# A change to a kernel

A Trainium2 kernel in raw Bass. Each change is traced through the code before it is run; then its result is given, and at the end why.

## The inputs

From the reference program:

~~~python
D_MODEL = 1024
BATCH = 1
SEQ = 256
DEPTH = 1
CHUNK = 64
N_PREV_CHUNKS = 8
HEAD_DIM = 64
N_HEADS_A = 8
REL_CLIP = 128
N_HEADS_B = 8
N_KV_B = 2
N_IDX_HEADS = 8
IDX_DIM = 64
TOPK_MAX = 256
Q_BLOCK = 128
ROPE_THETA = 500000.0
ROT_DIM = HEAD_DIM // 4
D_FF = 2816
EPS = 1e-6
WIDTH_A = N_HEADS_A * HEAD_DIM
WIDTH_B = N_HEADS_B * HEAD_DIM
WIDTH_KV_B = N_KV_B * HEAD_DIM
SPLIT_SIZES = (WIDTH_A, WIDTH_A, WIDTH_A,
               WIDTH_B, WIDTH_KV_B, WIDTH_KV_B,
               N_IDX_HEADS * IDX_DIM, IDX_DIM,
               N_IDX_HEADS,
               D_MODEL, D_MODEL)
D_IN = sum(SPLIT_SIZES)
DEPTH_2 = 4
N_MIXERS = 3
SB_HEADS = 16
SB_HEAD_DIM = D_MODEL // SB_HEADS
SB_Q_BLOCK = 128
CONV_WIDTH = 3
GLA_HEADS = 4
GLA_DK = D_MODEL // 2
GLA_DV = D_MODEL
GLA_DK_HEAD = GLA_DK // GLA_HEADS
GLA_DV_HEAD = GLA_DV // GLA_HEADS
GLA_GATE_RANK = 16
GLA_GATE_NORMALIZER = 16.0
GLA_CHUNK = 64
D_FF_2 = 4 * D_MODEL
RMS_EPS = 1e-6
_drawn_inputs = setup_inputs
def setup_inputs(seed=0):
    out = dict(first_inputs(seed))
    for name, value in second_inputs(seed + 1).items():
        if name != "x":
            out[name + "_2"] = value
    return out
def setup_inputs(seed=0):
    import zlib
    import numpy as np
    out = dict(_drawn_inputs(seed))
    spreads = {}
    factors = {'n3_g': 3.928, 'gla_b_gate_2': 3.127, 'gla_head_norm_2': 6.81}
    for name, (base, spread) in spreads.items():
        noise = np.random.default_rng([zlib.crc32(name.encode()), seed]).standard_normal(out[name].shape)
        drawn = base * np.exp(spread * noise) if base else spread * noise
        out[name] = __import__('jax').numpy.asarray(drawn.astype(out[name].dtype))
    for name, factor in factors.items():
        out[name] = (out[name] * factor).astype(out[name].dtype)
    return out
~~~

## The kernel

This version passes the check below. Parts that the changes do not touch are left out, as marked.

~~~python
from contextlib import ExitStack
import numpy as np
import concourse.bass as bass
from concourse import mybir
F32 = mybir.dt.float32
F32R = mybir.dt.float32r
I32 = mybir.dt.int32
SIGN = -2 ** 31
ALU = mybir.AluOpType
ACT = mybir.ActivationFunctionType
AX_X = mybir.AxisListType.X
P = 128
SEQ = 256
NT = SEQ // P
D = 1024
KT = D // P
# ... lines 17 to 43 left out
TURNED_KINDS = ("squared",)
def kind_is(stages, i, *kinds):
    return stages[i]["kind"] in kinds
def stage_list():
# ... lines 48 to 65 left out
    run = {k: 0 for k in ("part", "gain", "column", "y", "xt", "x", "acc", "lin", "tr", "job", "it", "sq", "gt", "chain",
                          "ht", "gw", "rows", "sb", "qk", "qka", "qkd", "rms", "var", "br")}
    for s in st:
        s.update({"n_" + k: v for k, v in run.items()})
        kind = s["kind"]
        if kind in QK_BANKS:
# ... lines 72 to 92 left out
        if kind in ("branch", "mix_gla"):
            run["y"] += 1
        if kind in ("mix_sb", "mix_conv"):
            run["xt"] += 1
        if kind in ("out", "gated", "squared"):
            run["acc"] += 1
        if kind in ("out", "branch"):
            run["part"] += 4
        if kind == "lin":
            run["lin"] += 2 * s["doubles"]
            run["job"] += 4 * s["doubles"]
            run["part"] += 4 * s["doubles"]
# ... lines 105 to 110 left out
        elif kind in ("gated", "squared"):
            iters, downs = (FF1_ITERS, 1) if kind == "gated" else (FF2_ITERS, 2)
            s["iters"], s["downs"] = iters, downs
            s["by_token"] = 2 if kind in TURNED_KINDS else iters
            run["it"] += s["by_token"]
            run["job"] += NT * iters
            run["gt" if kind == "gated" else "sq"] += NT * s["by_token"]
            run["gw" if kind == "gated" else "ht"] += (1 if kind == "gated" else NT) * (iters - s["by_token"])
            run["rows"] += kind in TURNED_KINDS
            run["part"] += (2 + downs) * iters
    for before, s in zip(st, st[1:]):
# ... lines 122 to 133 left out
def ffn_order(iters):
    order = [("up", i) for i in range(3)]
    for i in range(3, iters):
        order += [("down", i - 3), ("up", i)]
    return order + [("down", i) for i in range(iters - 3, iters)]
def ffn_parts(s):
    at, places = s["n_part"], {}
    for what, i in ffn_order(s["iters"]):
        n = 2 if what == "up" else s["downs"]
# ... lines 143 to 145 left out
def nth_job(j, t):
    return 1 + j + NT * t if j < 2 else NT * j + t + 1
def parts_freed(stages):
# ... lines 149 to 152 left out
    for s in stages:
        kind, n = s["kind"], s["n_part"]
        if kind in ("gated", "squared"):
            for (what, i), parts in ffn_parts(s).items():
                if what == "up":
                    by_use(parts[0])
                    freed[parts[1]] = ("job_done", s["n_job"] + nth_job(i, NT - 1))
                else:
                    for q in parts:
                        if (i, q) == (s["iters"] - 1, parts[-1]):
# ... lines 163 to 165 left out
        elif kind == "lin":
            for j in range(2 * s["doubles"]):
                by_use(n + 2 * j)
                freed[n + 2 * j + 1] = ("job_done", s["n_job"] + nth_job(j, NT - 1))
# ... lines 170 to 214 left out
def build(nc, x_in, w_parts, gains, first_in, const_in, suffix_in, bias_line, conv_w, gla_low, gla_up, gla_b, out):
    STAGES, TOTAL = stage_list()
    with ExitStack() as ctx:
# ... lines 218 to 228 left out
        hhi = sb("hhi", [P, NT, 8, P], F32R)
        hlo = sb("hlo", [P, NT, 8, P], F32R)
# ... lines 231 to 245 left out
        ps = ctx.enter_context(nc.psum_tensor("ps", [P, 8, BANK], F32))
        ident, gcol = first[:, 0:P], first[:, P:P + TOTAL["column"] * KT]
        Y = arena[:, 0:2048].rearrange("p (t d) -> p t d", t=NT)
        R = arena[:, 2048:3072].rearrange("p (t f) -> p t f", t=NT)
        H = [arena[:, 3072:4096].rearrange("p (t f) -> p t f", t=NT), arena[:, 0:1024].rearrange("p (t f) -> p t f", t=NT)]
# ... lines 251 to 263 left out
        OHI = hhi[:].rearrange("p t k n -> p (t k n)").rearrange("p (k n) -> p k n", k=KT)
        OLO = hlo[:].rearrange("p t k n -> p (t k n)").rearrange("p (k n) -> p k n", k=KT)
        SA = [arena[:, 4096 + 2 * SPAN * i:4096 + 2 * SPAN * (i + 1)].rearrange("p (h n) -> p h n", h=2) for i in range(3)]
        SZ = [proj[:, t, c:c + 2 * SPAN].rearrange("p (h n) -> p h n", h=2) for t in range(NT) for c in (3072, 3840)]
        SN_HI = [hhi[:].rearrange("p t k n -> p (t k n)")[:, 2 * SPAN * i:2 * SPAN * (i + 1)].rearrange("p (h n) -> p h n", h=2)
                 for i in range(2)]
        SN_LO = [hlo[:].rearrange("p t k n -> p (t k n)")[:, 2 * SPAN * i:2 * SPAN * (i + 1)].rearrange("p (h n) -> p h n", h=2)
# ... lines 271 to 286 left out
        WLOW = hhi[:, 0, 0:6, :].rearrange("p k n -> p (k n)").rearrange("p (k g n) -> p k g n", k=KT, g=3)
        WLOW_HI, WLOW_LO = WLOW[:, :, :, 0:16], WLOW[:, :, :, 16:32]
        WLOW_RAW = wlow[:].unsqueeze(2).to_broadcast([P, KT, 3, 16])
        WUP = hlo[0:96, 0, 0:4, :].rearrange("p k n -> p (k n)")
        LOW_SPLIT = hlo[0:96, 0, 4:6, :].rearrange("p k n -> p (k n)")
# ... lines 292 to 303 left out
        HHI_T = hhi[:].rearrange("p t k n -> p k t n")
        HLO_T = hlo[:].rearrange("p t k n -> p k t n")
# ... lines 306 to 341 left out
        ht_ready = sem("ht_ready")
# ... lines 343 to 350 left out
        hhi_ready = sem("hhi_ready")
        hlo_ready = sem("hlo_ready")
# ... lines 353 to 422 left out
        GAINS, PARTS = TOTAL["gain"], TOTAL["part"]
# ... lines 424 to 443 left out
        GLA_NORM = [s["norms"] for s in STAGES if s["kind"] == "mix_gla"][0]
        SPLITS = [0]
        for columns in COLUMNS:
            SPLITS.append(SPLITS[-1] + (1 if columns is None else PANELS))
        def split_count(n, kk):
            return SPLITS[n] + (1 if COLUMNS[n] is None else kk + 1)
        def wait_freed(eng, n):
            name, count = FREED[n]
            eng.wait_ge({"w_used": w_used, "job_done": job_done, "acc_ready": acc_ready, "br_ready": br_ready,
                         "br_tile": br_tile}[name], count)
        def acc_bank(s, t, c):
            return 2 * NT * (s["n_acc"] - 1) + 2 * t + c + 1
        def x_updates(s, t):
            return s["n_x"] + (t + 1) * s["updates"]
        def hidden_slots(s, i):
            kt = 2 * s["downs"]
# ... lines 460 to 465 stand in the diff
            return s["n_ht"] + 2 * (i - 2) + u + 1
        def gated_count(s, i):
            return s["n_gw"] + i - 1
        def turned_h(i, u):
            return H[i % 2][:, u, :].rearrange("p (k t n) -> p k t n", k=2, t=NT)
        def turned_banks(u, lower):
            return ps[:, 4 + 2 * u:6 + 2 * u, SEQ * lower:SEQ * (lower + 1)]
        class Steps:
            def __init__(self, eng, s):
                self.eng, self.s, self.n = eng, s, 0
            def mark(self, ins):
                self.n += 1
                ins.then_inc(self.s, 1)
            def wait(self):
                self.eng.wait_ge(self.s, self.n)
# ... lines 481 to 485 left out
        def _(sp):
# ... lines 487 to 516 left out
            for index, s in enumerate(STAGES):
# ... lines 518 to 527 left out
                elif kind == "store":
                    sp.wait_ge(x_half, s["n_x"] - s["last_updates"] * (NT - 1))
                    for t in range(NT):
                        for half in range(2):
                            cols = slice(half * BANK, (half + 1) * BANK)
# ... lines 533 to 537 left out
        def _(act):
# ... lines 539 to 543 left out
            def split_hi(n, kk):
# ... lines 545 to 548 left out
                if COLUMNS[n] is None:
                    nc.scalar.activation(whi[n % HIS][:], raw[n % LOS][:], ACT.Copy).then_inc(hi_ready, 1)
                else:
                    if n == 0 and kk % 2 == 0:
                        act.wait_ge(raw_in[0] if kk else half_in, 16)
                    cols = slice(kk * BANK, (kk + 1) * BANK)
                    nc.scalar.activation(whi[n % HIS][:, cols], raw[n % LOS][:, cols], ACT.Copy,
                                         scale=gcol[:, COLUMNS[n] + kk:COLUMNS[n] + kk + 1]).then_inc(hi_ready, 1)
            act.wait_ge(first_in_sem, 16)
            def hi_to(end, panels=0):
                while split[0] < PARTS and (split[0], split[1]) < (end, panels):
                    split_hi(split[0], split[1])
                    split[1] += 1
                    if COLUMNS[split[0]] is None or split[1] == PANELS:
                        split[0], split[1] = split[0] + 1, 0
            def root(st, c0, c1, var):
                act.wait_ge(var_ready, var + 1)
                step(nc.scalar.activation(st[:, 2, c0:c1], st[:, 1, c0:c1], ACT.Ln))
                nc.scalar.activation(st[:, 3, c0:c1], st[:, 2, c0:c1], ACT.Exp, scale=-0.5).then_inc(root_ready, 1)
            def ffn(s, gated):
                iters, kt, it0 = s["iters"], 2 * s["downs"], NT * s["n_it"]
                act0 = s["n_gt"] if gated else s["n_sq"]
# ... lines 571 to 577 stand in the diff
                    act.wait_ge(job_done, s["n_job"] + nth_job(i, t))
                    if i >= 1:
                        act.wait_ge(h_ready, it0 + nth_job(i - 1, t))
                    bank = up_bank(i, t)
                    if gated:
                        nc.scalar.activation(EG[:, t, :], ps[:, bank, 0:FF1_STEP], ACT.Exp,
                                             scale=stat[:, NEG_RS, ROW_NORM + t:ROW_NORM + t + 1]).then_inc(gexp_ready, 1)
                        if between is not None:
                            between(0)
                        act.wait_ge(gexp_ready, act0 + nth_job(i, t))
                        nc.scalar.activation(EG[:, t, :], EG[:, t, :], ACT.Ln, bias=1.0).then_inc(glog_ready, 1)
                        if between is not None:
                            between(1)
                        act.wait_ge(glog_ready, act0 + nth_job(i, t))
                        nc.scalar.activation(EG[:, t, :], EG[:, t, :], ACT.Exp, scale=-1.0).then_inc(sig_ready, 1)
                    else:
                        nc.scalar.activation(R[:, t, :], ps[:, bank, :], ACT.Relu,
                                             scale=stat[:, RS, ROW_NORM + t:ROW_NORM + t + 1]).then_inc(relu_ready, 1)
                        if between is not None:
                            between(0)
                            between(1)
                def turned_copy(i, u):
                    act.wait_ge(job_done, s["n_job"] + nth_job(i, u))
                    if i >= 3:
                        act.wait_ge(trelu_ready, turned_count(s, i - 1, u))
                    nc.scalar.activation(LOWER[u], turned_banks(u, 1), ACT.Copy).then_inc(tcopy_ready, 1)
                def turned_hidden_hi(i, u):
                    act.wait_ge(tsq_ready, turned_count(s, i, u))
                    wait_freed(act, place["down", i - 2][-1])
                    nc.scalar.activation(HHI_T[:, turned_slots(i, u), :, :], turned_h(i, u), ACT.Copy).then_inc(thi_ready, 1)
                first = s["n_part"]
                kind_turned = s["kind"] in TURNED_KINDS
                activate(0, 0)
                activate(1, 0)
                hi_to(first + 6)
                activate(0, 1)
                hi_to(first + (6 if gated else 8))
                activate(1, 1)
                if kind_turned:
                    act.wait_ge(row_ps, s["n_rows"] + 1)
                    nc.scalar.activation(ROW, ps[:, 3, 0:SEQ], ACT.Copy).then_inc(row_ready, 1)
                if kind_turned and not gated:
                    for i in range(2, iters):
                        after = place["down", i - 2][-1] + 1
                        if i == 2:
                            for j, t in ((0, 0), (0, 1), (1, 0)):
                                hidden_hi(j, t)
                            hi_to(after + 1)
                            hidden_hi(1, 1)
                        else:
                            hi_to(after + 1)
                            for u in range(2):
                                turned_hidden_hi(i - 1, u)
                        for u in range(2):
                            turned_copy(i, u)
                        hi_to(after + 4)
                    for u in range(2):
                        turned_hidden_hi(iters - 1, u)
                if kind_turned:
                    return
# ... lines 638 to 649 stand in the diff
            def lin(s):
                jobs, part0 = 2 * s["doubles"], s["n_part"]
                mix = s["woven"]
                tight = s["woven_kind"] in ("mix_ab", "mix_sb", "mix_gla")
                def evac(j, t):
                    act.wait_ge(norm_ready, s["norms"])
                    act.wait_ge(job_done, s["n_job"] + nth_job(j, t))
                    bank = lin_bank(2 if tight and j > 2 else j, t)
                    if job_width(mix, j) == SMALL:
                        pieces = ((C_KB, 0, 192), (C_KI + 64, 128, 64), (C_VB, 192, 136))
                    else:
                        pieces = ((j * BANK, 0, BANK),)
                    for column, at, width in pieces:
                        ins = nc.scalar.activation(proj[:, t, column:column + width], ps[:, bank, at:at + width], ACT.Copy,
                                                   scale=stat[:, RS, ROW_NORM + t:ROW_NORM + t + 1])
                    ins.then_inc(lin_evac if t == NT - 1 else lin_first, 1)
                if mix["kind"] == "mix_gla":
                    act.wait_ge(low_gained, 1)
                    nc.scalar.activation(WLOW_HI, WLOW_RAW, ACT.Copy).then_inc(wlow_hi_ready, 1)
                    nc.scalar.activation(WUP, wup[:], ACT.Copy).then_inc(wup_hi_ready, 1)
# ... lines 670 to 676 left out
            def turned_hi(s, t, half):
                b = 2 * t + half
                act.wait_ge(tr_ready, 4 * s["xt_tr"] + b + 1)
                nc.scalar.activation(xhi[:, 4 * half:4 * half + 4, t * P:(t + 1) * P],
                                     ps[:, b, :].rearrange("p (k n) -> p k n", k=4), ACT.Copy).then_inc(xhi_ready, 1)
            def squares(t, col):
                return nc.scalar.activation(JUNK[t], x[:, t, :], ACT.Square, scale=D ** -0.5, accum_out=stat[:, 0, col:col + 1])
            def bound(s, part):
                for t in range(NT):
                    if s["add"] == "rms":
                        c = slice(SUM_NORM + t, SUM_NORM + t + 1)
# ... lines 688 to 701 left out
                    if s["turn"]:
                        if t == 1 or s["add"] is not None:
                            hi_to(part + (4 if t == 1 else 3 if s["final"] else 2))
                        for half in range(2):
                            turned_hi(s, t, half)
                        if s["add"] is None:
                            hi_to(part + 2 + 2 * t)
# ... lines 709 to 711 left out
                        hi_to(part + (3 if t == 0 else 5))
                if s["turn"]:
                    root(stat, ROW_NORM, ROW_NORM + NT, s["n_var"] + (NT if s["final"] else 0))
                if s["add"] is None:
                    act.wait_ge(suffix_in_sem, 16)
                    nc.scalar.activation(suffix[:], SUFFIX_STAGE, ACT.Copy).then_inc(suffix_ready, 1)
            def copy_t(base, b, scale=1.0, dst=None):
                act.wait_ge(qk_tr, base + b + 1)
                d = dst if dst is not None else arena[:, b * BANK:(b + 1) * BANK]
                return nc.scalar.activation(d, ps[:, b % 4, :], ACT.Copy, scale=scale).then_inc(qk_act, 1)
            def ab_copy(b):
                act.wait_ge(qk_tr, b + 1)
                nc.scalar.activation(arena[:, b * BANK:(b + 1) * BANK], ps[:, AB_BANKS[b], :], ACT.Copy).then_inc(qk_act, 1)
# ... lines 725 to 740 left out
            def ab_turned(e):
                act.wait_ge(ptr_ready, e + 1)
                nc.scalar.activation(PAIR[e % 4], ps[:, 2:4, 0:SPAN], ACT.Copy).then_inc(pt_ready, 1)
            def ab_o_hi(e):
                act.wait_ge(pv_ready, e + 1)
                nc.scalar.activation(OHI[:, e, :], ps[:, 6 + e % 2, 0:SEQ], ACT.Copy).then_inc(o_hi_ready, 1)
# ... lines 747 to 846 left out
            def sb_copy(s, b):
                act.wait_ge(qk_tr, s["n_qk"] + b + 1)
                nc.scalar.activation(turned_tiles(b), ps[:, b % 2, :], ACT.Copy, scale=0.125 if b % 4 < 2 else 1.0
# ... lines 850 to 866 left out
            def sb_o_hi(s, b):
                act.wait_ge(sbpv_ready, 8 * s["n_sb"] + 2 * b + 2)
                nc.scalar.activation(xhi[:, 2 * b:2 * b + 2, :], ps[:, mixed_bank(b), :].rearrange("p (k n) -> p k n", k=2),
                                     ACT.Copy).then_inc(xhi_ready, 1)
# ... lines 871 to 919 left out
            def conv_copy(s, b):
                act.wait_ge(qk_tr, s["n_qk"] + b + 1)
                nc.scalar.activation(HT[:, 2 * b:2 * b + 2, 2:258], ps[:, b, :].rearrange("p (k n) -> p k n", k=2),
                                     ACT.Copy).then_inc(qk_act, 1)
            def conv_tap(s, pair):
                if pair % 2 == 0:
                    act.wait_ge(qk_act, s["n_qka"] + pair // 2 + 1)
                else:
                    act.wait_ge(qk_dve, s["n_qkd"] + pair // 2 + 1)
                for k in (2 * pair, 2 * pair + 1):
                    nc.scalar.activation(AC[:, k, :], HT[:, k, 0:256], ACT.Copy, scale=cw[:, k, 0:1]).then_inc(tap0_ready, 1)
            def conv_hi(b):
                act.wait_ge(conv_ready, b + 1)
                nc.scalar.activation(xhi[:, 2 * b:2 * b + 2, :], AC[:, 2 * b:2 * b + 2, :], ACT.Copy).then_inc(xhi_ready, 1)
# ... lines 934 to 976 left out
            def gla_keys_copy():
                act.wait_ge(kn_ps, 1)
                act.wait_ge(qk_scaled, 1)
                nc.scalar.activation(GKN, ps[:, 0, :], ACT.Copy).then_inc(kn_sb, 1)
# ... lines 981 to 997 left out
            def gla_lin(s, part0, evac):
                act.wait_ge(low_ready, 1)
                nc.scalar.activation(LOW_ROW, ps[0:96, 1, 0:SEQ], ACT.Copy)
                nc.scalar.activation(LOW, ps[0:96, 0, SEQ:2 * SEQ], ACT.Copy).then_inc(rms_row, 1)
                hi_to(part0 + 8, 1)
                act.wait_ge(low_scaled, 1)
                nc.scalar.activation(LOW_SPLIT, LOW, ACT.Copy).then_inc(low_hi_ready, 1)
# ... lines 1005 to 1062 left out
        def _(dve):
            step = Steps(dve, dve_step)
            split = [0, 0]
            def split_lo(n, kk):
                whole, hi, lo = raw[n % LOS], whi[n % HIS], wlo[n % LOS]
                dve.wait_ge(hi_ready, split_count(n, kk))
                if COLUMNS[n] is None:
                    nc.vector.tensor_tensor(lo[:], whole[:], hi[:].bitcast(F32), ALU.subtract).then_inc(lo_ready, 1)
                else:
                    cols = slice(kk * BANK, (kk + 1) * BANK)
                    nc.vector.scalar_tensor_tensor(out=lo[:, cols], in0=whole[:, cols],
                                                   scalar=gcol[:, COLUMNS[n] + kk:COLUMNS[n] + kk + 1],
                                                   in1=hi[:, cols].bitcast(F32), op0=ALU.mult, op1=ALU.subtract
# ... lines 1076 to 1094 left out
            def turned_lo_half(s, t, half):
                dve.wait_ge(xhi_ready, 4 * s["xt"] + 2 * t + half + 1)
                part = (slice(None), slice(4 * half, 4 * half + 4), slice(t * P, (t + 1) * P))
                nc.vector.tensor_tensor(xlo[part], ps[:, 2 * t + half, :].rearrange("p (k n) -> p k n", k=4),
                                        xhi[part].bitcast(F32), ALU.subtract).then_inc(xlo_ready, 1)
# ... lines 1100 to 1102 left out
            def bound(s, part):
                chain, q = s["n_chain"], s["n_gain"]
                def halves(update):
                    for half in range(2):
                        update(slice(half * BANK, (half + 1) * BANK), half).then_inc(x_half, 1)
                for t in range(NT):
# ... lines 1109 to 1120 left out
                    def gained(half):
                        cols = slice(half * BANK, (half + 1) * BANK)
                        return nc.vector.scalar_tensor_tensor(out=Y[:, t, cols], in0=ps[:, 2 * t + half, :], scalar=-0.5,
                                                              in1=gain[:, cols], op0=ALU.mult, op1=ALU.mult)
                    if s["add"] == "rms":
                        c = slice(SUM_NORM + t, SUM_NORM + t + 1)
# ... lines 1127 to 1155 left out
                    if s["turn"]:
                        if t == 1 or s["add"] is not None:
                            lo_to(part + (4 if t == 1 else 3 if s["final"] else 2))
                        turned_lo(s, t)
                        if t == 0:
                            lo_to(part + 3)
                if s["final"]:
                    dve.sem_inc(gain_used, 1)
                if s["turn"]:
                    c = slice(ROW_NORM, ROW_NORM + NT)
                    mean_square(stat, ROW_NORM, ROW_NORM + NT, chain)
                    lo_to(part + 5)
                    newton(stat, ROW_NORM, ROW_NORM + NT, chain)
                    nc.vector.tensor_scalar(stat[:, NEG_RS, c], stat[:, RS, c], -1.0, None, ALU.mult).then_inc(norm_ready, 1)
                if s["add"] is None:
                    dve.wait_ge(const_sem, 16)
                    dve.wait_ge(small_sem, 64)
                    c = (GLA_NORM - 1) * KT
                    nc.vector.tensor_tensor(wlow[:], wlow[:], gcol[:, c:c + KT].unsqueeze(2).to_broadcast([P, KT, 16]), ALU.mult
                                            ).then_inc(low_gained, 1)
            def ffn(s, gated):
                iters, kt, it0, gt0 = s["iters"], 2 * s["downs"], NT * s["n_it"], s["n_gt"]
                place = ffn_parts(s)
# ... lines 1179 to 1185 stand in the diff
                        return
                    bank, rs = up_bank(i, t), stat[:, RS, ROW_NORM + t:ROW_NORM + t + 1]
                    dve.wait_ge(sig_ready, gt0 + nth_job(i, t))
                    if i >= 2:
                        dve.wait_ge(ht_ready, it0 + NT * (i - 2) + t + 1)
                    step(nc.vector.scalar_tensor_tensor(out=R[:, t, 0:FF1_STEP], in0=ps[:, bank, 0:FF1_STEP], scalar=rs,
                                                        in1=EG[:, t, :], op0=ALU.mult, op1=ALU.mult))
                    nc.vector.scalar_tensor_tensor(out=H[i % 2][:, t, 0:FF1_STEP], in0=ps[:, bank, FF1_STEP:2 * FF1_STEP],
                                                   scalar=rs, in1=R[:, t, 0:FF1_STEP], op0=ALU.mult, op1=ALU.mult
                                                   ).then_inc(h_ready, 1)
                def turned_sum(i, u):
                    dve.wait_ge(tcopy_ready, turned_count(s, i, u))
                    nc.vector.tensor_tensor(LOWER[u], turned_banks(u, 0), LOWER[u], ALU.add).then_inc(tsum_ready, 1)
                def turned_relu(i, u):
                    dve.wait_ge(tsum_ready, turned_count(s, i, u))
                    if i == 2:
                        dve.wait_ge(row_ready, s["n_rows"] + 1)
                        dve.wait_ge(h_ready, it0 + nth_job(1, u))
# ... lines 1204 to 1208 left out
                def turned_hidden_lo(i, u):
                    dve.wait_ge(thi_ready, turned_count(s, i, u))
                    slots = turned_slots(i, u)
                    nc.vector.tensor_tensor(HLO_T[:, slots, :, :], turned_h(i, u), HHI_T[:, slots, :, :].bitcast(F32),
                                            ALU.subtract).then_inc(tlo_ready, 1)
                first = s["n_part"]
                kind_turned = s["kind"] in TURNED_KINDS
                if kind_turned and not gated:
                    lo_to(first + 8)
                    for i in range(2, iters):
                        after = place["down", i - 2][-1] + 1
                        if i == 2:
                            for j, t in ((0, 0), (0, 1), (1, 0)):
                                hidden_lo(j, t)
                            lo_to(after + 1)
                            hidden_lo(1, 1)
                        else:
                            lo_to(after + 1)
                            for u in range(2):
                                turned_hidden_lo(i - 1, u)
                        for u in range(2):
                            turned_sum(i, u)
                            turned_relu(i, u)
                        lo_to(after + 4)
                    for u in range(2):
                        turned_hidden_lo(iters - 1, u)
                    return
                gate(0, 0)
                gate(1, 0)
                lo_to(first + 6)
                gate(0, 1)
                lo_to(first + (6 if gated else 8))
                gate(1, 1)
# ... lines 1242 to 1255 stand in the diff
            def lin(s):
                jobs, part0 = 2 * s["doubles"], s["n_part"]
                mix = s["woven"]
                if mix["kind"] == "mix_gla":
                    dve.wait_ge(wlow_hi_ready, 1)
                    nc.vector.tensor_tensor(WLOW_LO, WLOW_RAW, WLOW_HI.bitcast(F32), ALU.subtract).then_inc(wlow_lo_ready, 1)
                    dve.wait_ge(wup_hi_ready, 1)
                    nc.vector.tensor_tensor(WUP[32:64, :], wup[32:64, :], WUP[32:64, :].bitcast(F32), ALU.subtract
                                            ).then_inc(wup_lo_ready, 1)
                lo_to(part0 + 8)
                {"mix_ab": ab_lin, "mix_sb": sb_lin, "mix_conv": conv_lin, "mix_gla": gla_lin}[mix["kind"]](mix, part0)
            def copy_t(base, b, scale=1.0, dst=None):
                dve.wait_ge(qk_tr, base + b + 1)
                d = dst if dst is not None else arena[:, b * BANK:(b + 1) * BANK]
                if scale == 1.0:
# ... lines 1271 to 1273 left out
            def mixed_lo(s, b, bank):
                dve.wait_ge(xhi_ready, 4 * s["n_xt"] + b + 1)
                nc.vector.tensor_tensor(xlo[:, 2 * b:2 * b + 2, :], ps[:, bank, :].rearrange("p (k n) -> p k n", k=2),
                                        xhi[:, 2 * b:2 * b + 2, :].bitcast(F32), ALU.subtract).then_inc(xlo_ready, 1)
# ... lines 1278 to 1309 left out
            def ab_mask():
                step.wait()
                step(nc.vector.tensor_scalar(MSK, IXS, TAKEN, 1.0, ALU.is_equal, ALU.subtract))
                step(nc.vector.tensor_scalar(MSK, MSK, -FAR, None, ALU.mult))
            def ab_biased(e):
# ... lines 1315 to 1319 left out
                if e < 4:
                    bias = BIAS[:, 2 * e:2 * e + 2, :]
                    nc.vector.scalar_tensor_tensor(out=PAIR[e % 4][:, :, 0:256], in0=ps[:, 0:2, 0:256], scalar=-0.125,
                                                   in1=bias[:, :, 255::-1], op0=ALU.mult, op1=ALU.subtract)
                    nc.vector.scalar_tensor_tensor(out=PAIR[e % 4][:, :, 256:384], in0=ps[:, 0:2, 256:384], scalar=-0.125,
                                                   in1=bias[:, :, 127::-1], op0=ALU.mult, op1=ALU.subtract).then_inc(biased, 1)
                else:
                    nc.vector.scalar_tensor_tensor(out=PAIR[e % 4], in0=ps[:, 0:2, 0:SPAN], scalar=-0.125,
                                                   in1=MSK.unsqueeze(1).to_broadcast([P, 2, SPAN]), op0=ALU.mult, op1=ALU.subtract
# ... lines 1329 to 1336 left out
            def ab_o_lo(e):
                dve.wait_ge(o_hi_ready, e + 1)
                nc.vector.tensor_tensor(OLO[:, e, :], ps[:, 6 + e % 2, 0:SEQ], OHI[:, e, :].bitcast(F32), ALU.subtract
# ... lines 1340 to 1351 left out
            def branch_sum(t, half):
                step.wait()
                cols = slice(half * BANK, (half + 1) * BANK)
# ... lines 1355 to 1465 left out
            def sb_low(s, p):
                dve.wait_ge(nhi_ready, 8 * s["n_sb"] + p + 1)
                nc.vector.tensor_tensor(SN_LO[p % 2], SA[p % 3], SN_HI[p % 2].bitcast(F32), ALU.subtract).then_inc(nlo_ready, 1)
            def sb_arg(s, p):
                dve.wait_ge(sum_done, 8 * s["n_sb"] + p + 1)
                nc.vector.tensor_tensor(SZ[p % 4], SZ[p % 4], sums(p), ALU.subtract).then_inc(arg_ready, 1)
# ... lines 1472 to 1527 left out
            def conv_taps(pair):
                for tap in (1, 2):
                    for k in (2 * pair, 2 * pair + 1):
# ... lines 1531 to 1542 left out
            def conv_lo(s, b):
                dve.wait_ge(xhi_ready, 4 * s["n_xt"] + b + 1)
                nc.vector.tensor_tensor(xlo[:, 2 * b:2 * b + 2, :], AC[:, 2 * b:2 * b + 2, :],
                                        xhi[:, 2 * b:2 * b + 2, :].bitcast(F32), ALU.subtract).then_inc(xlo_ready, 1)
            def conv_lin(s, part0):
# ... lines 1548 to 1552 left out
                for pair in range(2):
                    conv_taps(pair)
# ... lines 1555 to 1571 left out
            def gla_decays():
                dve.wait_ge(gl_ready, 1)
                step(nc.vector.scalar_tensor_tensor(out=GC, in0=GC, scalar=0.0, in1=GL, op0=ALU.min, op1=ALU.subtract))
# ... lines 1575 to 1578 left out
                nc.vector.tensor_tensor(K_SLOTS[:, :, 2:4, :], last[:, :, 1:3, :].to_broadcast([P, 4, 2, 64]), CHUNKS[:, :, 1:3, :],
                                        ALU.subtract)
                step(nc.vector.tensor_tensor(K_SLOTS[:, :, 0, :], last[:, :, 0, :].to_broadcast([P, 4, 64]), CHUNKS[:, :, 0, :],
                                             ALU.subtract))
# ... lines 1583 to 1585 left out
                nc.vector.tensor_tensor(GQX.rearrange("p (b n) -> p b n", n=16), c16, c16[:, :, 7:8].to_broadcast([P, 64, 16]),
                                        ALU.subtract).then_inc(gdiff_ready, 1)
            def gla_key_decays(a):
                w = 16 * (a + 1)
                c64 = GL.rearrange("p (c n) -> p c n", n=64)
                nc.vector.tensor_tensor(GK[a].rearrange("p (c n) -> p c n", n=w), c64[:, :, 16 * a + 7:16 * a + 8].to_broadcast([P, 16, w]),
                                        c64[:, :, 0:w], ALU.subtract).then_inc(gdiff_ready, 1)
# ... lines 1593 to 1614 left out
            def gla_swished(s, t, half):
# ... lines 1616 to 1620 left out
                cols = slice(half * BANK, (half + 1) * BANK)
                nc.vector.tensor_tensor(Y[:, t, cols], Y[:, t, cols], swish_half(t, half)[0], ALU.mult).then_inc(y_ready, 1)
            def gla_lin(s, part0):
# ... lines 1624 to 1627 left out
                nc.vector.tensor_tensor(LOW_SPLIT[64:96, :], LOW[64:96, :], LOW_SPLIT[64:96, :].bitcast(F32), ALU.subtract
# ... lines 1629 to 1700 left out
        def _(pool):
# ... lines 1702 to 1707 left out
            def squared(s):
                it0 = NT * s["n_it"]
                for i, t in ((0, 0), (1, 0), (0, 1), (1, 1)):
                    pool.wait_ge(relu_ready, s["n_sq"] + nth_job(i, t))
                    nc.gpsimd.tensor_tensor(H[i % 2][:, t, :], R[:, t, :], R[:, t, :], ALU.mult).then_inc(h_ready, 1)
                for i in range(2, FF2_ITERS):
                    for u in range(2):
                        pool.wait_ge(trelu_ready, turned_count(s, i, u))
                        if i < 4:
                            pool.wait_ge(ht_ready, it0 + NT * (i - 2) + u + 1)
                        else:
                            pool.wait_ge(tlo_ready, turned_count(s, i - 2, u))
                        nc.gpsimd.tensor_tensor(H[i % 2][:, u, :], R[:, u, :], R[:, u, :], ALU.mult).then_inc(tsq_ready, 1)
# ... lines 1721 to 1762 left out
            for s in STAGES:
# ... lines 1764 to 1770 left out
                elif kind == "mix_conv":
                    for half in range(2):
                        cols = slice(half * BANK, (half + 1) * BANK)
# ... lines 1774 to 1780 left out
        def _(pe):
            pe.wait_ge(first_in_sem, 16)
            def keep_clock(bank, n):
                for _ in range(n):
                    nc.tensor.transpose(ps[:, bank, SPAN:SPAN + P], ident, ident)
            def split_mm(out_ap, a_hi, a_lo, n, panel, first, last, width=BANK):
                wh = whi[n % HIS][:, panel * BANK:panel * BANK + width]
                wl = wlo[n % LOS][:, panel * BANK:panel * BANK + width]
# ... lines 1789 to 1795 left out
            def job(t, bank, parts, before=None, width=BANK):
                for j, n in enumerate(parts):
                    for kk in range(PANELS):
# ... lines 1799 to 1803 left out
                        ins = split_mm(ps[:, bank, 0:width], xhi[:, k, t * P:(t + 1) * P], xlo[:, k, t * P:(t + 1) * P],
                                       n, kk, k == 0, k == KT - 1, width)
# ... lines 1806 to 1808 left out
            def counted_job(t, bank, parts, before=None, width=BANK):
                job(t, bank, parts, before, width).then_inc(job_done, 1)
# ... lines 1811 to 1830 left out
            def ffn(s, gated):
                iters, downs, it0 = s["iters"], s["downs"], NT * s["n_it"]
                kt = 2 * downs
                place = ffn_parts(s)
                act_ready, act0 = (h_ready, it0) if gated else (relu_ready, s["n_sq"])
                def up(i, t):
                    last_one = 0 if i == 2 else i - 1
                    pe.wait_ge(act_ready, act0 + nth_job(last_one, t))
                    counted_job(t, up_bank(i, t), place["up", i])
                kind_turned = s["kind"] in TURNED_KINDS
                def rows_of_scales():
                    pe.wait_ge(norm_ready, s["norms"])
                    for t in range(NT):
                        ins = nc.tensor.transpose(ps[:, 3, t * P:(t + 1) * P],
                                                  stat[:, RS, ROW_NORM + t:ROW_NORM + t + 1].to_broadcast([P, P]), ident)
                    ins.then_inc(row_ps, 1)
                def up_turned(i, j, u):
                    n = place["up", i][j]
                    if j == 0 and i == 2:
                        for t in range(NT):
                            pe.wait_ge(act_ready, act0 + nth_job(u, t))
                    elif j == 0:
                        pe.wait_ge(tsum_ready, turned_count(s, i - 1, u))
                    for kk in range(PANELS):
# ... lines 1855 to 1857 left out
                        for m in (2 * u, 2 * u + 1):
                            cols = slice(kk * BANK + m * P, kk * BANK + (m + 1) * P)
                            nc.tensor.matmul(ps[:, 4 + m, :], whi[n % HIS][:, cols], xs[:, k, :, :].rearrange("p h n -> p (h n)"),
                                             start=(k == 0), stop=False)
                            ins = nc.tensor.matmul(ps[:, 4 + m, 0:SEQ], wlo[n % LOS][:, cols], xhi[:, k, :], start=False,
                                                   stop=(k == KT - 1))
                    if j == 1:
                        ins.then_inc(job_done, 1)
                    elif u == 1:
                        ins.then_inc(w_used, 1)
                def hidden_ready(i, t):
                    if not kind_turned or i < 2:
                        pe.wait_ge(hlo_ready, it0 + NT * i + t + 1)
                    else:
                        pe.wait_ge(tlo_ready, turned_count(s, i, 1))
                def turn_hidden(i, t):
                    pe.wait_ge(h_ready, it0 + nth_job(i, t))
# ... lines 1875 to 1886 stand in the diff
                    last = i == iters - 1 and j == downs - 1 and kk == 1
                    ins = split_mm(ps[:, 2 * t + c, :], hhi[:, t, k, :], hlo[:, t, k, :], place["down", i][j],
                                   2 * kk + c, first, last)
                    if last:
                        ins.then_inc(acc_ready, 1)
                    return ins
                def down_rows(i, j, kk, t, first):
                    for c in range(2):
                        ins = down_block(i, j, kk, t, c, first)
                    return ins
                def down(i):
                    if i == 0 and kind_turned:
                        hidden_ready(1, NT - 1)
                    else:
                        hidden_ready(i, NT - 1)
                    for j, n in enumerate(place["down", i]):
# ... lines 1903 to 1907 left out
                def down_tile(t, tail, after):
                    for i in tail:
                        hidden_ready(i, t)
                        for j, n in enumerate(place["down", i]):
                            weights(n)
                            if nxt is None and t == NT - 1 and (i, j) == (iters - 1, downs - 1):
# ... lines 1914 to 1917 left out
                            for kk in range(2):
                                ins = down_rows(i, j, kk, t, False)
                                if t == NT - 1 and kk == 1 and (i, j) != (iters - 1, downs - 1):
# ... lines 1921 to 1924 left out
                tail = [iters - 3, iters - 2, iters - 1] if gated else [iters - 2, iters - 1]
                if kind_turned:
                    rows_of_scales()
                    for i in range(2, iters):
                        if i == 2:
                            for j in range(2):
                                up_turned(2, j, 0)
                            for h, t in ((0, 0), (0, 1), (1, 0)):
                                turn_hidden(h, t)
                            up_turned(2, 0, 1)
                            turn_hidden(1, 1)
                            up_turned(2, 1, 1)
                        else:
                            for j in range(2):
                                for u in range(2):
                                    up_turned(i, j, u)
                        if i - 2 not in tail:
# ... lines 1942 to 1953 stand in the diff
                turn_at = {places[1]: 0, places[3]: 1}
                x_at = None
                if nxt is not None:
                    low = 4 if nxt["final"] else 2 if gated else 4
                    x_at = places[low]
                def after_tile0(i, j, kk):
                    if not kind_turned and (i, j, kk) in turn_at:
                        turn_hidden(iters - 1, turn_at[i, j, kk])
                def after_tile1(i, j, kk):
                    if (i, j, kk) == x_at:
                        for half in range(2):
                            turn_half(nxt, 0, half)
                down_tile(0, tail, after_tile0)
                down_tile(1, tail, after_tile1)
            def lin(s):
                base, part0, jobs = s["n_lin"], s["n_part"], 2 * s["doubles"]
# ... lines 1970 to 1983 left out
            def turn_half(s, t, half):
# ... lines 1985 to 1991 left out
                for k in range(4):
                    f = (4 * half + k) * P
                    ins = nc.tensor.transpose(ps[:, 2 * t + half, k * P:(k + 1) * P], source[:, t, f:f + P], ident)
# ... lines 1995 to 2054 left out
            def ab_turn(s, b):
# ... lines 2056 to 2064 left out
                for i in range(2):
                    c = 256 * b + P * i if b < 5 else C_QA + 256 * (b - 5) + P * i
                    for t in range(NT):
                        ins = nc.tensor.transpose(ps[:, AB_BANKS[b], i * 256 + t * P:i * 256 + (t + 1) * P], proj[:, t, c:c + P], ident)
                ins.then_inc(qk_tr, 1)
            def ab_products(q, k, b):
                for r in range(2):
                    qt, kt = tile_of(q)[64 * r:64 * r + 64, :], tile_of(k)[64 * r:64 * r + 64, :]
                    nc.tensor.matmul(ps[:, b + r, 0:256], qt[:, P:2 * P], kt, start=True, stop=True)
                for r in range(2):
                    qt, kt = tile_of(q)[64 * r:64 * r + 64, :], tile_of(k)[64 * r:64 * r + 64, :]
                    ins = nc.tensor.matmul(ps[:, b + r, 256:384], qt[:, 0:P], kt[:, 0:P], start=True, stop=True)
# ... lines 2077 to 2093 left out
            def ab_weights_turn(e):
                pe.wait_ge(p_ready, e + 1)
                pe.wait_ge(*((ix_relu, 4) if e == 0 else (pt_ready, e)))
                for r in range(2):
                    nc.tensor.transpose(ps[:, 2 + r, 0:128], PAIR[e % 4][:, r, 256:384], ident)
                    nc.tensor.transpose(ps[:, 2 + r, 128:256], PAIR[e % 4][:, r, 0:128], ident)
                    ins = nc.tensor.transpose(ps[:, 2 + r, 256:384], PAIR[e % 4][:, r, 128:256], ident)
# ... lines 2101 to 2196 left out
            def sb_turn(s, b):
# ... lines 2198 to 2203 left out
                for i in range(2):
                    c = (512, 1024, 1536, 2048)[b // 2] + 256 * (b % 2) + P * i
                    for t in range(NT):
                        ins = nc.tensor.transpose(ps[:, b % 2, i * 256 + t * P:i * 256 + (t + 1) * P], proj[:, t, c:c + P], ident)
# ... lines 2208 to 2334 left out
            def conv_turn(s, b):
                pe.wait_ge(conv_in, NT * (b // 2 + 1))
                for i in range(2):
                    for t in range(NT):
                        c = 256 * b + P * i
                        ins = nc.tensor.transpose(ps[:, b, i * 256 + t * P:i * 256 + (t + 1) * P], proj[:, t, c:c + P], ident)
                ins.then_inc(qk_tr, 1)
            def conv_gate_turn(s, b):
                pe.wait_ge(lin_evac, s["n_lin"] - 1 + b // 2)
                for i in range(2):
                    for t in range(NT):
                        c = 2 * D + 256 * b + P * i
                        ins = nc.tensor.transpose(ps[:, B_BANKS[b], i * 256 + t * P:i * 256 + (t + 1) * P], proj[:, t, c:c + P], ident)
# ... lines 2348 to 2390 left out
            def gla_low(s):
# ... lines 2392 to 2396 left out
                for t in range(NT):
                    ins = nc.tensor.transpose(ps[0:96, 1, t * P:(t + 1) * P],
                                              stat[:, RS, ROW_NORM + t:ROW_NORM + t + 1].to_broadcast([P, 96]), ident)
# ... lines 2400 to 2408 left out
            def gla_turn(s, b):
# ... lines 2410 to 2412 left out
                for i in range(2):
                    c = 256 * b + P * i
                    for t in range(NT):
                        ins = nc.tensor.transpose(ps[:, b, i * 256 + t * P:i * 256 + (t + 1) * P], proj[:, t, c:c + P], ident)
# ... lines 2417 to 2424 left out
            def gla_keys_turn(s):
                pe.wait_ge(qk_act, s["n_qka"] + 1)
                for h in range(4):
                    ins = nc.tensor.transpose(ps[:, 0, h * P:(h + 1) * P], GKS[:, h * 256 + 64:h * 256 + 192], ident)
# ... lines 2429 to 2559 left out
        both = np.concatenate([gate.reshape(D, FF1_ITERS, 1, FF1_STEP), up.reshape(D, FF1_ITERS, 1, FF1_STEP)], 2)
# ... lines 2561 to 2608 left out
~~~

## The check

Each version is built for the chip and then run in the instruction-level simulator with its race detector on. The run must end, and the outputs must be finite and agree with the reference within bounds. A version can fail by a data race, a semaphore race, a deadlock, NaN or inf, wrong values, a read of memory that it has not written, or a refusal by the build. The simulator fills memory that was never written with NaN and refuses most reads of bytes that still belong to an earlier tile.

## Change 1, to the kernel above

~~~diff
--- before.py
+++ after.py
@@ -460,6 +460,10 @@
             return slice(kt * (i % (8 // kt)), kt * (i % (8 // kt)) + kt)
         def hidden_bank(s, i, t):
             return 2 * i + t if s["kind"] in TURNED_KINDS else 6 + t
+        def hidden_columns(s, i):
+            width = 2 * s["downs"] * P
+            at = 0 if s["kind"] in TURNED_KINDS else width * (i % 2)
+            return slice(at, at + width)
         def turned_slots(i, u):
             return slice(4 * (i % 2) + 2 * u, 4 * (i % 2) + 2 * u + 2)
         def turned_count(s, i, u):
@@ -571,7 +575,7 @@
                 place = ffn_parts(s)
                 def hidden_hi(i, t):
                     act.wait_ge(ht_ready, it0 + NT * i + t + 1)
-                    nc.scalar.activation(hhi[:, t, hidden_slots(s, i), :], ps[:, hidden_bank(s, i, t), 0:kt * P].rearrange("p (k n) -> p k n", k=kt),
+                    nc.scalar.activation(hhi[:, t, hidden_slots(s, i), :], ps[:, hidden_bank(s, i, t), hidden_columns(s, i)].rearrange("p (k n) -> p k n", k=kt),
                                          ACT.Copy).then_inc(hhi_ready, 1)
                 def activate(i, t, between=None):
                     act.wait_ge(norm_ready, s["norms"])
@@ -638,12 +642,12 @@
                 for i in range(2, iters):
                     after = place["down", i - 2][-1] + 1
                     hi_to(after + (0 if gated and i == 2 else 2 if gated else 1))
-                    activate(i, 0, lambda t: hidden_hi(0 if i == 2 else i - 1, t))
+                    def pair_hi(n):
+                        for t in range(NT):
+                            hidden_hi(i - 2 + n, t)
+                    activate(i, 0, pair_hi if i % 2 == 0 else None)
                     hi_to(after + (3 if gated else 2))
                     activate(i, 1)
-                    if i == 2:
-                        for t in range(NT):
-                            hidden_hi(1, t)
                     hi_to(after + 4)
                 for t in range(NT):
                     hidden_hi(iters - 1, t)
@@ -1179,7 +1183,7 @@
                 def hidden_lo(i, t):
                     dve.wait_ge(hhi_ready, it0 + NT * i + t + 1)
                     part = (slice(None), t, hidden_slots(s, i), slice(None))
-                    nc.vector.tensor_tensor(hlo[part], ps[:, hidden_bank(s, i, t), 0:kt * P].rearrange("p (k n) -> p k n", k=kt),
+                    nc.vector.tensor_tensor(hlo[part], ps[:, hidden_bank(s, i, t), hidden_columns(s, i)].rearrange("p (k n) -> p k n", k=kt),
                                             hhi[part].bitcast(F32), ALU.subtract).then_inc(hlo_ready, 1)
                 def gate(i, t):
                     if not gated:
@@ -1242,14 +1246,13 @@
                 for i in range(2, iters):
                     after = place["down", i - 2][-1] + 1
                     lo_to(after + (0 if gated and i == 2 else 2 if gated else 1))
-                    for t in range(NT):
-                        hidden_lo(0 if i == 2 else i - 1, t)
+                    if i % 2 == 0:
+                        for pair in (i - 2, i - 1):
+                            for t in range(NT):
+                                hidden_lo(pair, t)
                     gate(i, 0)
                     lo_to(after + (3 if gated else 2))
                     gate(i, 1)
-                    if i == 2:
-                        for t in range(NT):
-                            hidden_lo(1, t)
                     lo_to(after + 4)
                 for t in range(NT):
                     hidden_lo(iters - 1, t)
@@ -1875,12 +1878,14 @@
                     if kind_turned:
                         if (i, t) == (1, 1):
                             pe.wait_ge(row_ready, s["n_rows"] + 1)
-                    elif i == 0:
+                    elif i < 2:
                         pe.wait_ge(act_ready, act0 + nth_job(1, t))
                     else:
-                        pe.wait_ge(hlo_ready, it0 + NT * (i - 1) + t + 1)
+                        pe.wait_ge(hlo_ready, it0 + NT * (i - 2) + t + 1)
+                    at = hidden_columns(s, i).start
                     for k in range(kt):
-                        ins = nc.tensor.transpose(ps[:, hidden_bank(s, i, t), k * P:(k + 1) * P], H[i % 2][:, t, k * P:(k + 1) * P], ident)
+                        ins = nc.tensor.transpose(ps[:, hidden_bank(s, i, t), at + k * P:at + (k + 1) * P],
+                                                  H[i % 2][:, t, k * P:(k + 1) * P], ident)
                     ins.then_inc(ht_ready, 1)
                 def down_block(i, j, kk, t, c, first):
                     k = hidden_slots(s, i).start + 2 * j + kk
@@ -1942,12 +1947,11 @@
                             down(i - 2)
                 for i in range(2, s["by_token"]):
                     up(i, 0)
-                    for t in range(NT):
-                        turn_hidden(0 if i == 2 else i - 1, t)
+                    if i % 2 == 0:
+                        for pair in (i - 2, i - 1):
+                            for t in range(NT):
+                                turn_hidden(pair, t)
                     up(i, 1)
-                    if i == 2:
-                        for t in range(NT):
-                            turn_hidden(1, t)
                     if i - 2 not in tail:
                         down(i - 2)
                 places = [(i, j, kk) for i in tail for j in range(downs) for kk in range(2)]
~~~

### Trace

1. The hunks, in order.
   - `hidden_columns` is new: a column range in a PSUM bank, 0 for squared, `width * (i % 2)` for gated.
   - ACT `hidden_hi` reads `ps` through it.
   - The ACT loop in gated stages runs two iterations' `hidden_hi` at even `i`, inside `activate(i, 0, pair_hi)`.
   - DVE `hidden_lo` reads through `hidden_columns`.
   - The DVE loop runs four `hidden_lo` at even `i`, before `gate(i, 0)`.
   - PE `turn_hidden` has new waits (`i < 2` on `act_ready`, else `hlo_ready` for `i - 2`) and a column offset `at`.
   - The PE loop turns `i-2` and `i-1` at even `i`, between `up(i, 0)` and `up(i, 1)`.

2. Shapes. Gated has `downs` = 1, so `kt` = 2 and `width` = 256. Columns are 0:256 for even i and 256:512 for odd i, inside the 512-column bank. Both parities of one t live in bank `6 + t`. Squared has `kt` = 4, width 512, at = 0, so it is unchanged, with separate banks 0 to 3. The operands are the same PSUM reads and fp32 transposes as before, so they stay legal.

3. Counts. D_FF = 2816 and two FF1_STEP halves fill a 512-column bank, giving FF1_STEP = 256 and 11 iterations. Loop i = 2..10. PE turns: i=2 gives 0,1; i=4 gives 2,3; i=6 gives 4,5; i=8 gives 6,7; i=10 gives 8,9; then `after_tile0` turns 10. ACT and DVE take the same order (0,0),(0,1),(1,0),(1,1),(2,0)..., and `hidden_hi(10)` and `hidden_lo(10)` come after the loop. `ht_ready` is raised as 2i+t+1 in that order, which is what the waits expect. No tile is missed or done twice.

4. Does `pair_hi` bind the wrong `i`? It is called inside the same trip's `activate`, at `between(0)` and `between(1)`, so n = 0 gives i-2 and n = 1 gives i-1. At odd i, None is tested by `if between is not None`. Closed.

5. Does H get overwritten before it is turned? `gate(4, 0)` writes H[0] and waits `ht_ready >= it0 + 2*2 + 0 + 1 = it0+5`, which is turn (2,0). `gate(3, 0)` waits it0+3, turn (1,0), done at i=2. `gate(5, 0)` waits it0+7, turn (3,0), done at i=4. Closed by that wait.

6. Could the engines deadlock at i=4? PE: `up(4, 0)` waits on `h_ready` of (3,0), produced in trip 3. Turn (2,0) waits `hlo_ready >= it0+1`, and turn (3,1) waits it0+4 and `h_ready` nth_job(3,1)=8; all come from earlier trips. ACT then finishes its exp and does `hidden_hi(2, t)` on `ht_ready` it0+5 and 6, then `hidden_hi(3, t)` on 7 and 8. DVE follows on `hhi_ready`, then `gate(4, 0)` on `sig_ready`. `down(2)` waits for `hidden_lo(2,1)`, count it0+6, reached in this trip. No circle there.

7. At i=4, `down(i-2)` now needs ACT to pass `hi_to(after + 2)` in the same trip. That call splits at most both parts of up(5). A circle would need a split slot held by down(2), two numbers back from up(5)[1], so a ring of only two. HIS and LOS are defined in lines left out. `hi_to(first + 6)` runs before `activate(0, 1)`, with several early parts live, which fits deeper rings; no printed line shows a circle.

8. Are the hhi/hlo slots free? `hidden_slots` is two wide, i % 4. At i=6, turns 4 and 5 reuse slots of 0 and 1, whose downs ran in trips 2 and 3. PE matmuls complete in program order (the Trainium skill, "TensorE: Matmul & The Clock Gate"), so the `ht_ready` of turn 4 implies down(0) and down(1) are done. At i=10, turns 8,9 follow down(7). Turn 10 takes slot 2 after down(6). Closed.

9. Are the same columns reused safely? Turn (2,0) overwrites bank 6, 0:256, last read by `hidden_lo(0, 0)`. The wait `it0 + NT * (i - 2) + t + 1` gives it0+1, exactly that instruction. Turn (3,0) waits it0+3, `hidden_lo(1, 0)`. Turn (10,0) waits it0+17, `hidden_lo(8, 0)`. By bytes, reuse is ordered. For i < 2 the wait on `act_ready` nth_job(1, t) is for `gate(1, t)`; `up_bank` itself is left out, but the old turn of 0 used that same release.

10. Who else is in the bank? Trip i=2, PE: turn (0,0) writes bank 6 cols 0:256 and raises `ht_ready` to it0+1; turn (0,1) writes bank 7; turn (1,0) writes bank 6 cols 256:512. Its waits are `h_ready >= it0+2` twice. Neither involves `hhi_ready` or `hlo_ready`.
    ACT: `hidden_hi(0, 0)` waits only `ht_ready >= it0+1`, then reads bank 6 cols 0:256. Nothing places that read before or after turn (1,0).
    The removed code had `turn_hidden(1, 0)` wait `hlo_ready >= it0+1`, so both ACT and DVE had left bank 6 first. That wait went.

11. Do disjoint columns save it? The Trainium skill, "PSUM — Partial Sum Buffer", says that two engines on one bank and the same 32-partition quadrant collide even at disjoint columns, and that guarding must be by bank and quadrant, not address. Both accesses span all 128 partitions. So the unordered pair is a bank conflict.

12. Does it recur? At i=4, turn (3,0) waits it0+3, from trip 2, while ACT may read bank 6 for `hidden_hi(2, 0)` and DVE for `hidden_lo(2, 0)`. DVE `hidden_lo(2, 0)` waits `hhi_ready >= it0+5`; ACT `hidden_hi(3, 0)` waits `ht_ready >= it0+7`; both read bank 6 with nothing between them, and reads against reads collide too. In the tail, turn (10,0) waits only for `hidden_lo(8, 0)`, while tile 9's copies may still read bank 6.

13. Could transposes damage the neighbour's data? They clear written bits, not data, and nothing accumulates in banks 6 and 7 while they run. Values stay correct if timing is lucky.

14. Weighing. Counts, slots, H buffers and byte reuse all close, so wrong values or a hang are not indicated. What stays open is PE writing one half of bank `6 + t` while ACT or DVE reads the other half, in every even trip of each gated stage. The remaining doubt is whether the detector judges by bank or only by bytes. The forecast is a data race in the form of a PSUM bank conflict, first at turn (1,0) against `hidden_hi(0, 0)`.

Verdict before the run: it fails with a data race (chance of passing: 17 in 100).

### Result

The version failed with a data race.

~~~text
PsumBankConflict: PSUM bank conflict (core 0): Activation READ(ps) and the earlier PE WRITE(ps) both use PSUM bank 6, partitions 0-31, and nothing orders them: the earlier instruction is PE instruction #151 and engine Activation is only synchronized with PE instructions through #147.
Prior Instruction I-8748 :  PE Matmult out=[dt.float32@ps_set+3456:[[4096, 128], [1, 128]]] in=[dt.float32@first_set:[[216, 128], [1, 128]], dt.float32@arena_set+128:[[6656, 128], [1, 128]]] start_tensor_calc=True stop_tensor_calc=True is_transpose=True tile_size=(128, 128) tile_position=(0, 0)  update:S[ht_ready]++1
Current Instruction I-769 : ACT Activation wait:S[ht_ready]>=1 out=[dt.float32r@hhi_set:[[2048, 128], [1, 256]]] in=[dt.float32@ps_set+3072:[[4096, 128], [1, 256]], 0, 1, 0] func=ActivationFunctionType.Copy  update:S[hhi_ready]++1
~~~

## Trying a fix

Steps 10 to 12 found this. PE instruction #151 is the write at 3456, bank 6's second half, turn (1, 0); I-769 waits only for `ht_ready` 1, synchronized through #147. Each bank must pass whole from PE to ACT to DVE and back, at all three waits.

~~~diff
--- before.py
+++ after.py
@@ -465,4 +465,6 @@
             at = 0 if s["kind"] in TURNED_KINDS else width * (i % 2)
             return slice(at, at + width)
+        def hidden_bank_end(s, i):
+            return i if s["kind"] in TURNED_KINDS else min(i + 1 - i % 2, s["iters"] - 1)
         def turned_slots(i, u):
             return slice(4 * (i % 2) + 2 * u, 4 * (i % 2) + 2 * u + 2)
@@ -575,5 +577,5 @@
                 place = ffn_parts(s)
                 def hidden_hi(i, t):
-                    act.wait_ge(ht_ready, it0 + NT * i + t + 1)
+                    act.wait_ge(ht_ready, it0 + NT * hidden_bank_end(s, i) + t + 1)
                     nc.scalar.activation(hhi[:, t, hidden_slots(s, i), :], ps[:, hidden_bank(s, i, t), hidden_columns(s, i)].rearrange("p (k n) -> p k n", k=kt),
                                          ACT.Copy).then_inc(hhi_ready, 1)
@@ -1182,5 +1184,5 @@
                 place = ffn_parts(s)
                 def hidden_lo(i, t):
-                    dve.wait_ge(hhi_ready, it0 + NT * i + t + 1)
+                    dve.wait_ge(hhi_ready, it0 + NT * hidden_bank_end(s, i) + t + 1)
                     part = (slice(None), t, hidden_slots(s, i), slice(None))
                     nc.vector.tensor_tensor(hlo[part], ps[:, hidden_bank(s, i, t), hidden_columns(s, i)].rearrange("p (k n) -> p k n", k=kt),
@@ -1882,5 +1884,5 @@
                         pe.wait_ge(act_ready, act0 + nth_job(1, t))
                     else:
-                        pe.wait_ge(hlo_ready, it0 + NT * (i - 2) + t + 1)
+                        pe.wait_ge(hlo_ready, it0 + NT * hidden_bank_end(s, i - 2) + t + 1)
                     at = hidden_columns(s, i).start
                     for k in range(kt):
~~~

Bank 6 now goes PE (0,0), (1,0), then ACT at `it0+3`, DVE at `it0+3`, and turn (2,0) at `it0+3`; bank 7 follows one count later. Iteration 10 has no partner and waits for its own copies, after turn (10,t) waits for (9,t). The risk is a circle from the later waits, but PE issues all four turns before `up(i, 1)`, using gates of earlier trips, so none shows. Users of banks 6 and 7 in left-out lines remain a smaller doubt. Chance of passing: 88 in 100.

The patched version passed the check.

The pass confirms the waits together; it was not run on a chip. The patch cures the conflict. It ends PE turning the second half while ACT copies the first, and ACT and DVE copying different halves together; both overlaps within one bank are what the bank rule forbids. "At all three waits" asks too much: before turn (2,0), `h_ready` at it0+5 already comes from `gate(2, 0)`, behind both `hidden_lo` of that bank in the in-order DVE queue. No hunk ran alone.

## Why change 1 failed

The PSUM page of the Trainium skill gives the deciding rule: two engines are kept apart by bank and quadrant, not by bytes. Before the change, turn (1,0) waited for `hidden_lo(0, 0)`, which itself waits for ACT's copy, so both readers had left the bank. A chip would be harmed if the accesses overlap: the same page measures error 1004 and wrong reads (this kernel on a chip: not run).

The trace in hindsight. Step 10 decided it: it named the pair that was reported and the removed `hlo_ready` wait. Step 11 supplied the rule. One claim is false: step 12 says that turn (10,0) waits only for `hidden_lo(8, 0)`. `turn_hidden` first waits `h_ready >= it0 + nth_job(10, 0)`, which is it0+21. `gate(10, 0)` raises that count, and it stands on DVE after all of `hidden_lo(9, t)`, each of which had waited for its ACT copy. The VectorE queue is in order, so iteration 9's copies have left banks 6 and 7 by then. The failing run settles the doubt in step 14: the detector judges by bank and partitions.

Step 7 rested on left-out definitions of HIS and LOS; the patched version keeps those `hi_to` calls and passes, so no circle arises there. Step 9 left `up_bank` unseen. Step 12's other conflicts at i=4 (turn (3,0) against iteration 2's reads, and ACT read against DVE read) are not reported by the message, which names one pair. In the patched version the first is closed by ACT's wait for the turn of iteration 3, and the second by DVE's wait for ACT's copy of iteration 3. No run tested either alone.

To carry over. When a change packs a second PE result into the free half of a PSUM bank, check that any two accesses by different engines to that bank and a shared quadrant are ordered, an ACT read against a DVE read included, since disjoint columns do not separate them.
